# A change to a kernel

A Trainium2 kernel in Tile for eight cores. Each change is traced through the code before it is run; then its result is given, and at the end why.

## The inputs

From the reference program:

~~~python
D_MODEL = 2048
BATCH = 1
SEQ = 256
DEPTH = 1
CHUNK = 64
PLE_DIM = 256
ATT_HEAD_DIM = 64
ATT_HEADS = D_MODEL // ATT_HEAD_DIM
ATT_KV_HEADS = ATT_HEADS // 8
WINDOW = 128
WIN_CHUNKS = WINDOW // CHUNK
ROPE_THETA = 10000.0
ATT_WIDTH = ATT_HEADS * ATT_HEAD_DIM
ATT_KV_WIDTH = ATT_KV_HEADS * ATT_HEAD_DIM
DN_KEY_DIM = 128
DN_VAL_DIM = 128
DN_HEADS = D_MODEL // DN_VAL_DIM
DN_QK_WIDTH = DN_HEADS * DN_KEY_DIM
DN_V_WIDTH = DN_HEADS * DN_VAL_DIM
DN_CONV_CH = 2 * DN_QK_WIDTH + DN_V_WIDTH
CONV_WIDTH = 4
D_FF = ((8 * D_MODEL + 3 * 256 - 1) // (3 * 256)) * 256
IN_SPLITS = (ATT_WIDTH, ATT_KV_WIDTH, ATT_KV_WIDTH, DN_QK_WIDTH, DN_QK_WIDTH, DN_V_WIDTH,
             DN_V_WIDTH, DN_HEADS, DN_HEADS, D_MODEL, D_MODEL)
IN_IS_VALUE = (False, False, True, False, False, True, False, False, False, False, False)
IN_WIDTH = sum(IN_SPLITS)
LN_EPS = 1e-5
RMS_EPS = 1e-6
L2_EPS = 1e-6
DEEPNORM_ALPHA = (2.0 * DEPTH) ** 0.25
~~~

The reference program's inputs, by name, type and shape, before any split over the cores:

~~~text
x: bfloat16 [1, 256, 2048]
p: bfloat16 [1, 1, 256, 256]
w_in: bfloat16 [1, 2048, 14880]
b_in: bfloat16 [1, 14880]
att_sinks: bfloat16 [1, 32]
dn_conv_w: bfloat16 [1, 4, 6144]
dn_a_log: bfloat16 [1, 16]
dn_dt_bias: bfloat16 [1, 16]
dn_norm_g: bfloat16 [1, 128]
w_br_att: bfloat16 [1, 2048, 2048]
w_br_dn: bfloat16 [1, 2048, 2048]
w_out: bfloat16 [1, 2048, 2048]
ln_mix_g: bfloat16 [1, 2048]
ln_mix_b: bfloat16 [1, 2048]
w_ffn_gate: bfloat16 [1, 2048, 5632]
w_ffn_up: bfloat16 [1, 2048, 5632]
w_ffn_down: bfloat16 [1, 5632, 2048]
w_ple_gate: bfloat16 [1, 2048, 2048]
b_ple_gate: bfloat16 [1, 2048]
w_ple_proj: bfloat16 [1, 256, 2048]
ln_ffn_g: bfloat16 [1, 2048]
ln_ffn_b: bfloat16 [1, 2048]
~~~

## The kernel

This version passes the check below. Parts that the changes do not touch are left out, as marked.

~~~python
from contextlib import ExitStack
import ml_dtypes
import numpy as np
import concourse.bass as bass
from concourse import mybir
F32 = mybir.dt.float32
BF = mybir.dt.bfloat16
ALU = mybir.AluOpType
AF = mybir.ActivationFunctionType
AX = mybir.AxisListType
ALPHA = 2.0**0.25
C8 = ("core_a", "core_b", "hbm")
AQ, AK, AV, DQ, DK, DV, DZ, DB, DA, GA, GB = (
    0, 2048, 2304, 2560, 4608, 6656, 8704, 10752, 10768, 10784, 12832)
def input_shard_spec():
    return {
        "att_sinks": (None, C8),
        "dn_a_log": (None, C8),
        "dn_dt_bias": (None, C8),
        "w_br_att": (None, None, C8),
        "w_br_dn": (None, None, C8),
        "w_out": (None, None, C8),
# ... lines 23 to 31 left out
CB = {}
def _consts():
    bf = ml_dtypes.bfloat16
    parts = []
    def put(name, a):
        a = np.asarray(a, np.float32)
        full = np.zeros((128, a.shape[1]), np.float32)
        if a.shape[0] == 64:
            a = np.concatenate([a, a], axis=0)
        full[: a.shape[0]] = a
        CB[name] = (sum(p.shape[1] for p in parts), a.shape[0], a.shape[1])
        parts.append(full)
    perm = np.zeros((128, 128))
    for m in range(128):
        if m % 64 < 32:
# ... lines 47 to 49 left out
    put("perm", perm)
    put("dupi", np.concatenate([np.eye(64), np.eye(64)], axis=1))
    put("dupp", np.concatenate([perm[:64, :64], perm[:64, :64]], axis=1))
    put("inv", np.full((8, 128), 1.0 / 2048))
    i = np.arange(64)
    for b in (1, 2, 4, 8, 16, 32):
        m = ((i[:, None] // b) % 2 == 0) & (i[None, :] // b == i[:, None] // b + 1)
        put("mask%d" % b, m)
    d = np.arange(128) % 32
    ang = np.arange(256, dtype=np.float32)[None, :] * (
        np.float32(10000.0) ** (-d.astype(np.float32) / 32.0))[:, None]
    put("cos", np.cos(ang))
    put("sin", np.sin(ang))
    ahi = np.float32(bf(2 * ALPHA))
    alo = np.float32(2 * ALPHA) - ahi
    put("ahi", np.eye(128) * ahi)
    put("alo", np.eye(128) * alo)
    cb = np.concatenate(parts, axis=1).astype(bf)
    u = (i[:, None] <= i[None, :]).astype(np.float32)
    ls = (i[:, None] > i[None, :]).astype(np.float32)
    cf = np.concatenate([u, ls, np.ones((64, 128), np.float32)], axis=1)
    e32 = np.zeros((128, 32), np.float32)
    e32[:32] = np.eye(32)
    cf = np.concatenate([np.concatenate([cf, cf], axis=0), e32], axis=1)
    i2 = np.concatenate([np.eye(64), np.eye(64)], axis=0)
    ci = np.concatenate([np.eye(128), np.ones((128, 128)), i2], axis=1).astype(bf)
    return cb, cf, ci
def kernel(tc, ins, outs):
    with ExitStack() as es:
        _kernel(tc, ins, outs, es)
def _kernel(tc, ins, outs, es_):
# ... lines 81 to 90 left out
    V, A, P, PE = nc.vector, nc.scalar, nc.gpsimd, nc.tensor
    def bc(ap, shape):
        return ap.to_broadcast(shape)
    enter = es_.enter_context
    wp = enter(tc.sbuf_pool(name="w", bufs=1))
# ... lines 96 to 98 left out
    def PS(shape, dt=F32, tag="a"):
        return pp.tile(shape, dt, name="ps" + tag, tag=tag, bufs={"c": 4, "f": 2, "a": 2}[tag])
    def S(shape, dt, name):
        return sp.tile(shape, dt, name=name)
    bA = gp.tile([128, 4096], BF, name="bA")
    G = gp.tile([128, 12288], BF, name="G")
    st_g = gp.tile([8, 2, 512], BF, name="st_g")
    fs_g = gp.tile([128, 2, 8, 2], F32, name="fs_g")
    cc = enter(tc.collective(
        replica_groups=[list(range(8))],
        shared_outs=[bA[:], G[:], st_g[:], fs_g[:]],
        sems=18,
    ))
    bA_att = bA[:].rearrange("p (r f) -> p r f", r=8)
    bA_h = bA[:].rearrange("p (a r f) -> p a r f", a=2, r=8)
    dnb = G[:, 0:4096].rearrange("p (a r f) -> p a r f", a=2, r=8)
    merb = G[:, 4096:8192].rearrange("p (a r f) -> p a r f", a=2, r=8)
    zb_g = (dnb[:, 0], bA_h[:, 0])
    act0 = G[:, 2048:8192].rearrange("p (r f) -> p r f", r=8)
    act1 = [G[:, o:o + 2048].rearrange("p (r f) -> p r f", r=8) for o in (8192, 10240)] + [bA_h[:, 1]]
    def scratch(i, dt, parts, a):
        v = G[0:parts, 8192 + i * 512:8192 + (i + 1) * 512]
        if dt == F32:
            v = v.bitcast(F32)
        return v.rearrange("p (a b) -> p a b", a=a)
    def scratch2(i):
        return G[:, 4096 + i * 256:4096 + (i + 1) * 256].rearrange("p (a b) -> p a b", a=4)
    si = iter(cc.sems)
    def gather(dst, src, pat="R p f -> S p R f"):
        sem = next(si)
        inc = cc.remote_dma_broadcast_einops(dst, src, remote_sem=sem, repeat=pat)
        cc.wait_inc(sem, inc, acquire=[dst])
    ep_ctx = tc.sbuf_pool(name="early", bufs=1)
    ea_ = ep_ctx.__enter__()
    def E(shape, dt, name, tag=None, bufs=None):
        kw = {} if tag is None else dict(tag=tag, bufs=bufs or 1)
        return ea_.tile(shape, dt, name=name, **kw)
    ci = S([128, 320], BF, "ci")
    A.dma_start(out=ci[:], in_=ci_d[:, :])
    cb = S([128, cb_np.shape[1]], BF, "cb")
    cf = S([128, 288], F32, "cf")
    nc.scalar.preload_act_table_set("natural_log_exp_and_others")
    wft = wp.tile([128, 16, 2, 256], BF, name="wft")
    xr = x.rearrange("(t p) c -> p t c", p=128)
    xsl = []
    for q in range(4):
        xs = wft[:, 2 * q:2 * q + 2].rearrange("p a z b -> p (a z b)").rearrange("p (t c) -> p t c", t=2)
        nc.sync.dma_start(out=xs, in_=xr[:, :, q * 512:(q + 1) * 512])
        xsl.append(xs)
    def C(name):
        o, p, n = CB[name]
        return cb[:p, o:o + n]
# ... lines 151 to 154 left out
    A.dma_start(out=rows1[0:8, :], in_=b_in[0, DQ:DB].rearrange("(s c) -> s c", s=4)[:, bass.ds(o256, 256)].rearrange("s (j c) -> s j c", j=2))
    A.dma_start(out=rows1[8:32, :],
                in_=ins["dn_conv_w"][0].rearrange("t (s c) -> (t s) c", s=3)[:, bass.ds(o256, 256)].rearrange("a (j c) -> a j c", j=2))
    bbias = S([32, 1], BF, "bbias")
    A.dma_start(out=bbias[:], in_=b_in[0, DB:DB + 32].rearrange("(p o) -> p o", o=1), allow_slow_non_contiguous=True)
    alog = S([128, 2], BF, "alog")
    A.dma_start(out=alog[:], in_=ins["dn_a_log"][:, :].to_broadcast([128, 2]))
    dtb = S([128, 2], BF, "dtb")
    A.dma_start(out=dtb[:], in_=ins["dn_dt_bias"][:, :].to_broadcast([128, 2]))
    A.dma_start(out=cf[:], in_=cf_d[:, :])
# ... lines 165 to 171 left out
    P.memset(qbd[:], 0.0)
    eps2 = S([128, 2], F32, "eps2")
    P.memset(eps2[:, 0:1], 4e-6 * 4e-6 * 128)
    ident, ones, idd = ci[:, 0:128], ci[:, 128:256], ci[:, 256:320]
    U, Ls, ones_f = cf[:, 0:64], cf[:, 64:128], cf[:, 128:256]
    xT = E([128, 16, 256], BF, "xT")
# ... lines 178 to 184 left out
    def wtile(cols, name):
        return wp.tile([128, 16, cols], BF, name=name, tag="w8", bufs=9)
    def wload(t, src, c0, n, pieces=1):
        r = src.rearrange("(k p) c -> p k c", p=128)
        st = 16 // pieces
        for i in range(pieces):
            nc.sync.dma_start(out=t[:, i * st:(i + 1) * st, c0:c0 + n], in_=r[:, i * st:(i + 1) * st, :])
    def wcols(base, n, mul=None):
        off = base + (o256 if mul is None else mul)
        return w_in[:, bass.ds(off, n)]
    wba = wp.tile([128, 16, 32], BF, name="wba")
# ... lines 196 to 205 left out
    wkv = wp.tile([128, 16, 128], BF, name="wkv")
# ... lines 207 to 230 left out
    wload(wbra, ins["w_br_att"][0], 0, 256)
    wbrd = wtile(256, "wbrd")
    wload(wbrd, ins["w_br_dn"][0], 0, 256)
    wpp = wp.tile([128, 2, 256], BF, name="wpp")
    nc.sync.dma_start(out=wpp[:], in_=ins["w_ple_proj"][0].rearrange("(k p) c -> p k c", p=128))
# ... lines 236 to 244 left out
    wload(wout, ins["w_out"][0], 0, 256)
    wfg, wfu = ins["w_ffn_gate"][0], ins["w_ffn_up"][0]
    wg01 = wtile(256, "wg01")
    wload(wg01, wfg[:, 0:256], 0, 256)
    wu01 = wtile(256, "wu01")
    wload(wu01, wfu[:, 0:256], 0, 256)
    pr1 = S([128, 32], F32, "pr1")
    tp = PS([128, 32], BF)
    PE.transpose(tp[:], rows1[:], ident[0:32, 0:32])
    V.tensor_copy(pr1[:], tp[:])
    def projF(w, pair):
        ps = PS([128, 2, 256], tag="f")
        for j in range(pair):
            for k in range(16):
                PE.matmul(ps[:, j, :], lhsT=w[:, k, j * 128:(j + 1) * 128], rhs=xT[:, k, :],
                          start=(k == 0), stop=(k == 15))
        return ps
    def ba_stage():
        bat = PS([32, 256])
        for k in range(16):
            PE.matmul(bat[:], lhsT=wba[:, k, :], rhs=xT[:, k, :], start=(k == 0), stop=(k == 15))
        A.activation(ba[:], bat[:], AF.Identity, bias=bbf[:])
        bap = PS([128, 4, 32])
        for h in range(2):
            for c in range(4):
                PE.matmul(bap[hp[h], c, :], lhsT=ba[:, c * 64:(c + 1) * 64], rhs=cf[0:32, 256:288], start=True, stop=True)
        for z in (1, 0):
            for h in range(2):
                V.tensor_copy(bal[hp[h], z], bap[hp[h], :, bass.ds(pid * 2 + (h + 16 * z), 1)].rearrange("p c o -> p (c o)"))
    hp = (slice(0, 64), slice(64, 128))
# ... lines 275 to 279 left out
    def M(i):
        return sm[:, i, :]
    def MB(i, n):
        return bc(sm[:, i, :].unsqueeze(2), [128, 4, n])
    ck = E([128, 2, 256], BF, "ck")
    cv = E([128, 2, 256], BF, "cv")
    cq = E([128, 2, 256], BF, "cq")
    def conv_stage(w, seg, dst):
        diag = E([128, 8, 128], BF, "diag", "diag", 2)
        for j in range(2):
# ... lines 290 to 292 left out
        ps = projF(w, 2)
# ... lines 294 to 301 left out
        V.scalar_tensor_tensor(out=dst[:], in0=th[:], scalar=1.0, in1=cp[:], op0=ALU.add, op1=ALU.mult)
# ... lines 303 to 309 left out
    V.tensor_scalar(out=M(0), in0=bal[:, 1], scalar1=adx[:, 1:2], scalar2=None, op0=ALU.add)
    A.activation(M(1), M(0), AF.Abs)
    A.activation(M(2), M(1), AF.Exp, scale=-1.0)
    ln_i = A.activation(M(3), M(2), AF.Ln, bias=1.0)
    V.scalar_tensor_tensor(out=M(4), in0=M(0), scalar=0.0, in1=M(3), op0=ALU.max, op1=ALU.add)
    V.tensor_scalar(out=M(5), in0=M(4), scalar1=ea[:], scalar2=-1.0, op0=ALU.mult, op1=ALU.mult)
# ... lines 316 to 322 left out
    P.tensor_tensor(out=gS, in0=bc(Ls.unsqueeze(1), [128, 4, 64]), in1=gb_, op=ALU.mult)
    P.tensor_tensor(out=gU, in0=bc(U.unsqueeze(1), [128, 4, 64]), in1=gb_, op=ALU.mult)
# ... lines 325 to 337 left out
    D = E([128, 4, 64], F32, "D")
# ... lines 339 to 348 left out
    V.tensor_scalar(out=M(7), in0=ssk[:], scalar1=4e-6, scalar2=None, op0=ALU.add)
    V.reciprocal(M(8), M(7))
    V.tensor_scalar(out=M(9), in0=M(6), scalar1=1.0, scalar2=0.5, op0=ALU.add, op1=ALU.mult)
    V.tensor_tensor(out=M(10), in0=M(9), in1=M(8), op=ALU.mult)
    V.tensor_tensor(out=D[:], in0=D[:], in1=MB(10, 64), op=ALU.mult)
# ... lines 354 to 358 left out
    N = E([128, 4, 64], BF, "N", "NP", 1)
    V.tensor_tensor(out=N[:], in0=gk[:], in1=D[:], op=ALU.mult)
# ... lines 361 to 364 left out
    def XTt(nm):
        return E([128, 4, 64], BF, nm, nm, 2)
    def mm8(ps, l, r):
        for h in range(2):
            for c in range(4):
                PE.matmul(ps[hp[h], c, :], lhsT=l[hp[h], c, :], rhs=r(h, c), start=True, stop=True)
    X_ = XTt("X")
    V.tensor_tensor(out=X_[:], in0=bc(idd.unsqueeze(1), [128, 4, 64]), in1=Nb[1], op=ALU.subtract)
    tps = PS([128, 4, 64], tag="c")
    mm8(tps, X_, lambda h, c: idd[hp[h], :])
    T_ = XTt("T")
    A.copy(T_[:], tps[:])
    for b in (2, 4, 8, 16, 32):
        zp = PS([128, 4, 64], tag="c")
        mm8(zp, Nb[b], lambda h, c: T_[hp[h], c, :])
        Z = E([128, 4, 64], BF, "Z", "Z", 2)
        A.copy(Z[:], zp[:])
        if b < 32:
            tp_ = PS([128, 4, 64], tag="c")
            mm8(tp_, X_, lambda h, c: Z[hp[h], c, :])
            T2 = XTt("T")
            V.tensor_tensor(out=T2[:], in0=T_[:], in1=tp_[:], op=ALU.subtract)
        xp = PS([128, 4, 64], tag="c")
        mm8(xp, Z, lambda h, c: X_[hp[h], c, :])
        X2 = XTt("X")
        V.tensor_tensor(out=X2[:], in0=X_[:], in1=xp[:], op=ALU.subtract)
        X_, T_ = X2, T2
    def tokT(src, dst):
        tpp = PS([128, 4, 128])
        for h in range(2):
            for c in range(4):
                PE.matmul(tpp[hp[h], c, :], lhsT=src[:, h, c * 64:(c + 1) * 64], rhs=ident, start=True, stop=True)
        A.copy(dst, tpp[:])
    V.tensor_scalar(out=M(11), in0=M(7), scalar1=0.25, scalar2=None, op0=ALU.mult)
    V.tensor_tensor(out=M(13), in0=M(10), in1=eg[:, 4:8], op=ALU.mult)
# ... lines 400 to 403 left out
    P.tensor_tensor(out=kTe, in0=kT, in1=bc(eg[:, 0:4].unsqueeze(2), [128, 4, 128]), op=ALU.mult)
    P.tensor_tensor(out=M(12), in0=M(11), in1=half[:], op=ALU.pow)
    P.tensor_tensor(out=kd[:], in0=kT, in1=MB(13, 128), op=ALU.mult)
    P.tensor_tensor(out=D[:], in0=D[:], in1=bc(U.unsqueeze(1), [128, 4, 64]), op=ALU.mult)
# ... lines 408 to 411 left out
    P.tensor_tensor(out=vTs, in0=vT, in1=MB(12, 128), op=ALU.mult)
    conv_stage(wdq, 0, cq)
    egr = E([128, 8, 64], BF, "egr")
    for h in range(2):
        erp = PS([128, 4, 64])
        PE.matmul(erp[:].rearrange("p a b -> p (a b)"), lhsT=ones_f[hp[h], :], rhs=gU[hp[h]].rearrange("p a b -> p (a b)"), start=True, stop=True)
        A.activation(egr[:, 4 * h:4 * h + 4, :], erp[:], AF.Exp)
    sqq = E([128, 2, 256], BF, "sqq")
    A.activation(sqq[:], cq[:], AF.Square, scale=float(np.sqrt(4e-6 * 128)))
    kq = PS([128, 4, 64])
    for h in range(2):
        for c in range(4):
            cs = slice(c * 64, (c + 1) * 64)
            PE.matmul(kq[hp[h], c, :], lhsT=ck[:, h, cs], rhs=cq[:, h, cs], start=True, stop=True)
    PT = E([128, 4, 64], BF, "PT", "NP", 1)
    V.tensor_tensor(out=PT[:], in0=kq[:], in1=D[:], op=ALU.mult)
    qd = E([128, 2, 4, 64], BF, "qd")
    P.tensor_tensor(out=qd[:].rearrange("p h c t -> p (h c) t"), in0=cq[:].rearrange("p h (c t) -> p (h c) t", c=4), in1=egr[:], op=ALU.mult)
# ... lines 430 to 432 left out
    up = PS([128, 4, 128], tag="c")
    mm8(wpz, X_, lambda h, c: kTe[hp[h], c, :])
    mm8(up, X_, lambda h, c: vTs[hp[h], c, :])
    A.mul(nw[:], wpz[:], -1.0)
    V.tensor_copy(u[:], up[:])
    Mt = E([128, 4, 128], BF, "Mt")
    Qe = E([128, 6, 64], BF, "Qe")
    Sf = E([128, 2, 128], F32, "Sf")
    Sb = E([128, 3, 2, 128], BF, "Sb")
    s1 = [PS([128, 3, 128], tag="c") for _ in range(2)]
    for h in range(2):
        PE.matmul(s1[h][:, 0, :], lhsT=kd[hp[h], 0, :], rhs=u[hp[h], 0, :], start=True, stop=True)
        for c in (1, 2):
            PE.matmul(s1[h][:, c, :], lhsT=nw[hp[h], c, :], rhs=kd[hp[h], c, :], start=True, stop=True)
    for h in range(2):
        V.tensor_copy(Sb[:, 0, h, :], s1[h][:, 0, :])
        A.copy(Mt[:, h:4:2, :], s1[h][:, 1:3, :])
    sps = [PS([128, 128], tag="c") for _ in range(2)]
    for h in range(2):
        PE.matmul(sps[h][:], lhsT=kd[hp[h], 1, :], rhs=u[hp[h], 1, :], start=True, stop=False)
        PE.matmul(sps[h][:], lhsT=Mt[:, h, :], rhs=Sb[:, 0, h, :], start=False, stop=True)
    A.copy(Sf[:, 0, :], s1[0][:, 0, :])
    A.copy(Sf[:, 1, :], s1[1][:, 0, :])
    for h in range(2):
        V.scalar_tensor_tensor(out=Sb[:, 1, h, :], in0=Sf[:, h, :], scalar=dch[:, h * 4 + 1:h * 4 + 2], in1=sps[h][:], op0=ALU.mult, op1=ALU.add)
    for h in range(2):
        V.scalar_tensor_tensor(out=Sf[:, h, :], in0=Sf[:, h, :], scalar=dch[:, h * 4 + 1:h * 4 + 2], in1=sps[h][:], op0=ALU.mult, op1=ALU.add)
    qp = [PS([128, 3, 64]) for _ in range(2)]
    for h in range(2):
        for c in (1, 2, 3):
            PE.matmul(qp[h][:, c - 1, :], lhsT=nw[hp[h], c, :], rhs=PT[hp[h], c, :], start=True, stop=True)
        V.tensor_tensor(out=Qe[:, h:6:2, :], in0=qp[h][:], in1=qd[:, h, 1:4, :], op=ALU.add)
    sps2 = [PS([128, 128], tag="c") for _ in range(2)]
    for h in range(2):
        PE.matmul(sps2[h][:], lhsT=kd[hp[h], 2, :], rhs=u[hp[h], 2, :], start=True, stop=False)
        PE.matmul(sps2[h][:], lhsT=Mt[:, 2 + h, :], rhs=Sb[:, 1, h, :], start=False, stop=True)
    for h in range(2):
        V.scalar_tensor_tensor(out=Sb[:, 2, h, :], in0=Sf[:, h, :], scalar=dch[:, h * 4 + 2:h * 4 + 3], in1=sps2[h][:], op0=ALU.mult, op1=ALU.add)
    pr2 = S([128, 44], F32, "pr2")
    tp = PS([128, 44], BF)
    PE.transpose(tp[:], rows2[:], ident[0:44, 0:44])
    V.tensor_copy(pr2[:], tp[:])
    def flat(t):
        return t[:].rearrange("p a b -> p (a b)")
    psq = projF(waq, 2)
    qs = E([128, 2, 256], BF, "qs")
    for j in range(2):
        A.activation(qs[:, j, :], psq[:, j, :], AF.Identity, bias=pr2[:, j:j + 1])
    pskv = PS([128, 256], tag="f")
    for k in range(16):
        PE.matmul(pskv[:], lhsT=wkv[:, k, :], rhs=xT[:, k, :], start=(k == 0), stop=(k == 15))
    kvb = E([128, 256], BF, "kvb")
    A.activation(kvb[:], pskv[:], AF.Identity, bias=pr2[:, 2:3])
    krp = PS([128, 2, 256])
    PE.matmul(krp[:, 0, :], lhsT=C("dupi")[0:64], rhs=kvb[0:64, :], start=True, stop=True)
# ... lines 488 to 496 left out
    t3 = G[:, 11776:12288].rearrange("p (a b) -> p a b", a=2)
    co = CB["cos"][0]
    V.tensor_tensor(out=t3, in0=krp[:], in1=cb[:, co:co + 512].rearrange("p (a b) -> p a b", a=2), op=ALU.mult)
    V.tensor_tensor(out=kr[:], in0=t3[:, 0], in1=t3[:, 1], op=ALU.add)
    V.tensor_tensor(out=t1, in0=qs[:], in1=bc(C("cos").unsqueeze(1), [128, 2, 256]), op=ALU.mult)
    rp = PS([128, 2, 256])
    PE.matmul(rp[:].rearrange("p a b -> p (a b)"), lhsT=C("perm"), rhs=qs[:].rearrange("p a b -> p (a b)"), start=True, stop=True)
    V.tensor_tensor(out=t2, in0=rp[:], in1=bc(C("sin").unsqueeze(1), [128, 2, 256]), op=ALU.mult)
    for hh in range(2):
        ps_ = slice(hh * 64, hh * 64 + 64)
        V.tensor_tensor(out=qbd[ps_, :, :, hh, :], in0=t1[ps_].rearrange("p j (c t) -> p j c t", c=4),
                        in1=t2[ps_].rearrange("p j (c t) -> p j c t", c=4), op=ALU.add)
    sinkf = E([128, 2], F32, "sinkf")
    V.tensor_copy(sinkf[:], sink[:])
    mine_att = S([128, 2, 256], BF, "mine_att")
    op_ = PS([128, 2, 256], tag="c")
    zbb = S([128, 4], F32, "zbb")
    V.tensor_scalar(out=zbb[:, 0:2], in0=pr1[:, 6:8], scalar1=0.5, scalar2=None, op0=ALU.mult)
    V.tensor_scalar(out=zbb[:, 2:4], in0=pr1[:, 6:8], scalar1=pr2[:, 7:8], scalar2=None, op0=ALU.mult)
    zps = projF(wdz, 2)
    zb = E([128, 2, 256], F32, "zb")
    zt = E([128, 2, 256], F32, "zt", "th", 1)
    for j in range(2):
        A.activation(zt[:, j, :], zps[:, j, :], AF.Tanh, scale=0.5, bias=zbb[:, j:j + 1])
        zb_i = A.activation(zb[:, j, :], zps[:, j, :], AF.Identity, scale=pr2[:, 7:8], bias=zbb[:, 2 + j:3 + j])
    zg = E([128, 2, 256], F32, "zg")
    V.scalar_tensor_tensor(out=zg[:], in0=zt[:], scalar=1.0, in1=zb[:], op0=ALU.add, op1=ALU.mult)
    scps, nms, sms, pbs = [], [], [], []
    for j in range(2):
        scp = PS([128, 4, 128], tag="c")
        for c in range(4):
            k0 = max(0, (c - 1) * 64)
            n = 64 if c == 0 else 128
            PE.matmul(scp[:, c, 0:n], lhsT=qbd[:, j, c].rearrange("p a b -> p (a b)"), rhs=kr[:, k0:k0 + n], start=True, stop=True)
        scps.append(scp)
    with tc.issue_after(zb_i.ins):
        lnexp_i = A.preload_act_table_set("natural_log_exp_and_others")
    mine_dn = [S([128, 2, 128], BF, "mine_dn%d" % i) for i in range(2)]
    for hf in range(2):
        ts = slice(hf * 128, hf * 128 + 128)
        osq = E([128, 2, 128], BF, "osq", "osq", 2)
        ops = [PS([128, 128], tag="c") for _ in range(2)]
        for h in range(2):
            for c in (2 * hf, 2 * hf + 1):
                d_ = ops[h][:, (c % 2) * 64:(c % 2) * 64 + 64]
                PE.matmul(d_, lhsT=u[hp[h], c, :], rhs=PT[hp[h], c, :], start=True, stop=(c == 0))
                if c:
                    PE.matmul(d_, lhsT=Sb[:, c - 1, h, :], rhs=Qe[:, (c - 1) * 2 + h, :], start=False, stop=True)
            A.activation(osq[:, h], ops[h][:], AF.Square, scale=float(np.sqrt(4.0 / 128)))
        rp = PS([128, 2, 128])
        PE.matmul(rp[:], lhsT=ones, rhs=osq[:], start=True, stop=False)
        PE.matmul(rp[:], lhsT=ones, rhs=sqq[:, :, ts], start=False, stop=True)
        rs = E([128, 2, 128], F32, "rs", "rs", 1)
        with tc.issue_after(lnexp_i.ins):
            A.activation(rs[:], rp[:], AF.Ln, bias=eps2[:, 0:1])
            dn_i = A.activation(rs[:], rs[:], AF.Exp, scale=-0.5)
        V.tensor_tensor(out=rs[:], in0=rs[:], in1=zg[:, :, ts], op=ALU.mult)
        for h in range(2):
            V.tensor_tensor(out=mine_dn[hf][:, h], in0=rs[:, h], in1=ops[h][:], op=ALU.mult)
        gather(dnb[:, hf], mine_dn[hf][:].rearrange("p a b -> p (a b)"))
    def gated(dst, src, gate):
        P.tensor_copy(dst[:, 0, 0:1], gate)
        nc.sync.dma_start(out=dst, in_=src.rearrange("(k p) c -> p k c", p=128))
    gated(wft[:, :, 1], wfu[:, 448:704], mine_dn[1][:, 1, 127:128])
    for j in range(2):
        mx = E([128, 4], F32, "mx%d" % j)
        V.tensor_reduce(out=mx[:, 1:4], in_=scps[j][:, 1:4, :], axis=AX.X, op=ALU.max)
        V.tensor_reduce(out=mx[:, 0:1], in_=scps[j][:, 0, 0:64], axis=AX.X, op=ALU.max)
        nm = E([128, 4], F32, "nm%d" % j)
        V.tensor_scalar(out=nm[:], in0=mx[:], scalar1=0.125, scalar2=sinkf[:, j:j + 1], op0=ALU.mult, op1=ALU.max)
        V.tensor_scalar(out=nm[:], in0=nm[:], scalar1=-1.0, scalar2=None, op0=ALU.mult)
        nms.append(nm)
    for j in range(2):
        es = E([128, 4, 128], F32, "es", "f2", 2)
        sume = E([128, 4], F32, "sume%d" % j)
        esk = E([128, 4], F32, "esk%d" % j)
        A.activation(esk[:], nms[j][:], AF.Exp, bias=sinkf[:, j:j + 1])
        for c in range(4):
            n = 64 if c == 0 else 128
            es_i = A.activation(es[:, c, 0:n], scps[j][:, c, 0:n], AF.Exp, scale=0.125, bias=nms[j][:, c:c + 1], accum_out=sume[:, c:c + 1])
        V.tensor_tensor(out=sume[:], in0=sume[:], in1=esk[:], op=ALU.add)
        V.reciprocal(sume[:], sume[:])
        pb = E([128, 4, 128], BF, "pb", "pb", 2)
        for c in range(4):
            n = 64 if c == 0 else 128
            V.tensor_scalar(out=pb[:, c, 0:n], in0=es[:, c, 0:n], scalar1=sume[:, c:c + 1], scalar2=None, op0=ALU.mult)
        pbs.append(pb)
    for j in range(2):
        pT = E([128, 4, 128], BF, "pT", "pT", 2)
        ptp = PS([128, 4, 128], BF)
        for c in range(4):
            n = 64 if c == 0 else 128
            PE.transpose(ptp[0:n, c, :], pbs[j][:, c, 0:n], ident)
        V.tensor_copy(pT[:, 1:4, :], ptp[:, 1:4, :])
        V.tensor_copy(pT[0:64, 0, :], ptp[0:64, 0, :])
        for c in range(4):
            n = 64 if c == 0 else 128
            for hh in range(2):
                PE.matmul(op_[hh * 64:hh * 64 + 64, j, c * 64:(c + 1) * 64], lhsT=vw[0:n, max(0, c - 1), :],
                          rhs=pT[0:n, c, hh * 64:hh * 64 + 64], start=True, stop=True)
    V.tensor_copy(mine_att[:], op_[:])
    gather(bA_att, flat(mine_att))
    gts = []
    hb = S([128, 4], F32, "hb")
    V.tensor_scalar(out=hb[:], in0=pr2[:, 3:7], scalar1=0.5, scalar2=None, op0=ALU.mult)
    def merge_gate(gi, w):
        gps = projF(w, 2)
        gt = S([128, 2, 256], F32, "gt%d" % gi)
        for j in range(2):
            i_ = A.activation(gt[:, j, :], gps[:, j, :], AF.Tanh, scale=0.5, bias=hb[:, gi * 2 + j:gi * 2 + j + 1])
        gts.append(gt)
        return i_
    gated(wft[:, :, 0], wfg[:, 448:704], mine_att[:, 1, 255:256])
    with tc.issue_after(dn_i.ins), tc.issue_after(es_i.ins):
        merge_gate(0, wga)
        gt_i = merge_gate(1, wgb)
    xoT = S([128, 2, 256], BF, "xoT")
    P.tensor_copy(xoT[:], xT[:, bass.ds(pid * 2, 2), :])
    ptp2 = PS([128, 2, 256], BF)
    for j in range(2):
        for t in range(2):
            PE.transpose(ptp2[:, j, t * 128:(t + 1) * 128], pls[:, t, j * 128:(j + 1) * 128], ident)
    plT = E([128, 2, 256], BF, "plT")
    A.copy(plT[:], ptp2[:])
    plp = PS([128, 2, 256])
    for t in range(2):
        for k in range(2):
            PE.matmul(plp[:, t, :], lhsT=plT[:, k, t * 128:(t + 1) * 128], rhs=wpp[:, k, :], start=(k == 0), stop=(k == 1))
# ... lines 625 to 628 left out
    def L(shape, dt, name, tag=None, bufs=None):
        kw = {} if tag is None else dict(tag=tag, bufs=bufs or 1)
        return lt_.tile(shape, dt, name=name, **kw)
    eps4 = 4e-5
    dum = L([128, 2], F32, "dum")
    with tc.issue_after(gt_i.ins):
        ln1_i = A.preload_act_table_set("natural_log_exp_and_others")
    eps4t = L([128, 1], F32, "eps4t")
    P.memset(eps4t[:], eps4)
    mact = [L([128, 768], BF, "mact0"), L([128, 768], BF, "mact1")]
    for m_ in mact:
        P.memset(m_[64:128, 640:768], 0.0)
    def contract(wt, src, tag):
        ps = PS([128, 2, 128], tag=tag)
        for j in range(2):
            for k in range(16):
                PE.matmul(ps[:, j, :], lhsT=wt[:, k, j * 128:(j + 1) * 128],
                          rhs=src(k), start=(k == 0), stop=(k == 15))
        return ps
    m2 = L([128, 2, 256], F32, "m2")
    for hf in range(2):
        ts = slice(hf * 128, hf * 128 + 128)
        ydp = contract(wbrd, lambda k: dnb[:, hf, k // 2, (k % 2) * 128:(k % 2 + 1) * 128], "f")
        V.scalar_tensor_tensor(out=m2[:, :, ts], in0=gts[1][:, :, ts], scalar=1.0, in1=ydp[:], op0=ALU.add, op1=ALU.mult)
        yap = contract(wbra, lambda k: bA_att[:, k // 2, (k % 2) * 256 + hf * 128:(k % 2) * 256 + hf * 128 + 128], "f")
        m1 = L([128, 2, 128], F32, "m1", "m1", 2)
        mer = L([128, 2, 128], BF, "mer", "mer", 2)
        V.scalar_tensor_tensor(out=m1[:], in0=gts[0][:, :, ts], scalar=1.0, in1=yap[:], op0=ALU.add, op1=ALU.mult)
        mer_i = V.tensor_tensor(out=mer[:], in0=m1[:], in1=m2[:, :, ts], op=ALU.add)
        gather(merb[:, hf], flat(mer))
    with tc.issue_after(mer_i.ins):
        V.tensor_copy(wft[:, :, 1, 0:64], wft[:, :, 1, 192:256])
    zm = L([128, 2, 2, 128], BF, "zm")
    hT = L([128, 16, 256], BF, "hT")
    ho = L([128, 2, 256], BF, "ho")
    rstd, nb = [], []
    def z_mm(hf):
        return contract(wout, lambda k: merb[:, hf, k // 2, (k % 2) * 128:(k % 2 + 1) * 128], "f")
    def z_out(hf, mxp):
        ts = slice(hf * 128, hf * 128 + 128)
        for j in range(2):
            V.scalar_tensor_tensor(out=zm[:, hf, j], in0=xoT[:, j, ts], scalar=2 * ALPHA, in1=mxp[:, j], op0=ALU.mult, op1=ALU.add)
        gather(zb_g[hf], zm[:, hf].rearrange("p a b -> p (a b)"))
    def st_stage(hf):
        zsq = L([128, 2, 128], BF, "zsq", "zsq", 2)
        for j in range(2):
            A.activation(zsq[:, j], zm[:, hf, j], AF.Square)
        stp = PS([1, 256])
        for j in range(2):
            PE.matmul(stp[:, 0:128], lhsT=ones[:, 0:1], rhs=zm[:, hf, j], start=(j == 0), stop=(j == 1))
        for j in range(2):
            PE.matmul(stp[:, 128:256], lhsT=ones[:, 0:1], rhs=zsq[:, j], start=(j == 0), stop=(j == 1))
        sth = L([1, 512], BF, "sth%d" % hf)
        V.tensor_copy(sth[:, 0:256], stp[:])
        V.tensor_tensor(out=sth[:, 256:512], in0=stp[:], in1=sth[:, 0:256], op=ALU.subtract)
        gather(st_g[:, hf], sth[:], "R p f -> S (R p) f")
    def ln_stage(hf):
        rep = PS([128, 2, 128])
        inv = C("inv")
        PE.matmul(rep[:].rearrange("p a b -> p (a b)"), lhsT=inv, rhs=st_g[:, hf, 0:256], start=True, stop=False)
        i_ = PE.matmul(rep[:].rearrange("p a b -> p (a b)"), lhsT=inv, rhs=st_g[:, hf, 256:512], start=False, stop=True)
        msq = L([128, 128], F32, "msq", "msq", 2)
        var = L([128, 128], F32, "var", "var", 2)
        r_ = L([128, 128], F32, "rstd%d" % hf)
        n_ = L([128, 128], F32, "nb%d" % hf)
        with tc.issue_after(ln1_i.ins):
            A.activation(msq[:], rep[:, 0], AF.Square)
        V.tensor_tensor(out=var[:], in0=rep[:, 1], in1=msq[:], op=ALU.subtract)
        V.tensor_scalar(out=var[:], in0=var[:], scalar1=0.0, scalar2=None, op0=ALU.max)
        A.activation(var[:], var[:], AF.Ln, bias=eps4t[:])
        e_ = A.activation(r_[:], var[:], AF.Exp, scale=-0.5)
        n_i = V.scalar_tensor_tensor(out=n_[:], in0=rep[:, 0], scalar=-1.0, in1=r_[:], op0=ALU.mult, op1=ALU.mult)
        rstd.append(r_)
        nb.append(n_)
        return i_, e_
    def norm(dst, src, hf, grow, brow):
        def jv(t):
            return t[:].unsqueeze(1).to_broadcast([128, 2, 128])
        a = L([128, 2, 128], F32, "lna", "lna", 3)
        V.tensor_tensor(out=a[:], in0=src, in1=jv(rstd[hf]), op=ALU.mult)
        i_ = V.tensor_tensor(out=a[:], in0=a[:], in1=jv(nb[hf]), op=ALU.add)
        A.activation(dst[:, 0, hf * 128:(hf + 1) * 128], a[:, 0, :], AF.Identity, scale=pr2[:, grow:grow + 1], bias=pr2[:, brow:brow + 1])
        if hf == 0 and grow < 40:
            A.activation(dst[:, 1, hf * 128:(hf + 1) * 128], a[:, 1, :], AF.Identity, scale=pr2[:, grow + 1:grow + 2], bias=pr2[:, brow + 1:brow + 2])
        else:
            P.tensor_scalar(out=dst[:, 1, hf * 128:(hf + 1) * 128], in0=a[:, 1, :], scalar1=pr2[:, grow + 1:grow + 2], scalar2=pr2[:, brow + 1:brow + 2], op0=ALU.mult, op1=ALU.add)
        return i_
    z_out(0, z_mm(0))
    st_stage(0)
    mx1 = z_mm(1)
    rep0_i, _ = ln_stage(0)
    nr_i = norm(hT[:, 0:2, :], zb_g[0][:, 0, :], 0, 8, 24)
    with tc.issue_after(nr_i.ins), tc.issue_after(rep0_i.ins):
        z_out(1, mx1)
        st_stage(1)
    wu23 = wtile(256, "wu23")
    gated(wu23[:], wfu[:, 256:512], zm[:, 1, 1, 127:128])
    wg23 = wtile(256, "wg23")
    gated(wg23[:], wfg[:, 256:512], zm[:, 1, 1, 127:128])
    for r in range(1, 8):
        norm(hT[:, 2 * r:2 * r + 2, :], zb_g[0][:, r, :], 0, 8 + 2 * r, 24 + 2 * r)
    rep1_i, e1_i = ln_stage(1)
    with tc.issue_after(e1_i.ins):
        tanh_i = A.preload_act_table_set("exp_and_others")
    wpg = wtile(256, "wpg")
    A.copy(wpg[:, 0, 0:1], rstd[1][:, 0:1])
    nc.sync.dma_start(out=wpg[:], in_=ins["w_ple_gate"][0].rearrange("(k p) c -> p k c", p=128))
    wdr = ins["w_ffn_down"][0].rearrange("(r f) c -> r f c", r=8)
    wd4h = wp.tile([128, 2, 8, 256], BF, name="wd4h", tag="w8", bufs=9)
    wdl = []
    for js in ((0, 1), (2, 3)):
        w = wp.tile([128, 2, 8, 256], BF, name="wd%d" % js[0], tag="w8", bufs=9)
        for n, j in enumerate(js):
            A.copy(w[:, n, 0, 0:1], rstd[1][:, 0:1])
            nc.sync.dma_start(out=w[:, n], in_=wdr[:, j * 128:(j + 1) * 128].rearrange("r p c -> p r c"))
            wdl.append(w[:, n])
    A.copy(wd4h[:, 0, 0, 0:1], rstd[1][:, 0:1])
    nc.sync.dma_start(out=wd4h[:, 0], in_=wdr[:, 512:640].rearrange("r p c -> p r c"))
    nc.sync.dma_start(out=wd4h[0:64, 1], in_=wdr[:, 640:704].rearrange("r p c -> p r c"))
    wdl.append(wd4h[:, 0])
    def pair_out(v, dst):
        v4 = v.rearrange("p (t z) f -> p t z f", t=2)
        th = L([128, 2, 128], F32, "fth", "fth", 2)
        A.activation(th[:], v4[:, :, 0, :], AF.Tanh, scale=0.5)
        s_ = L([128, 2, 128], F32, "fs", "fs", 2)
        V.scalar_tensor_tensor(out=s_[:], in0=th[:], scalar=1.0, in1=v4[:, :, 0, :], op0=ALU.add, op1=ALU.mult)
        V.tensor_tensor(out=dst.rearrange("p (a b) -> p a b", a=2), in0=s_[:], in1=v4[:, :, 1, :], op=ALU.mult)
    def last_out(v, dst):
        ub = L([64, 128], F32, "ub", "ub", 2)
        A.copy(ub[:], v[64:128, 2, :])
        g2 = v[:, 0:3:2, :]
        th = L([128, 2, 128], F32, "fth", "fth", 2)
        A.activation(th[:], g2, AF.Tanh, scale=0.5)
        s_ = L([128, 2, 128], F32, "fs", "fs", 2)
        V.scalar_tensor_tensor(out=s_[:], in0=th[:], scalar=1.0, in1=g2, op0=ALU.add, op1=ALU.mult)
        V.tensor_tensor(out=dst[:, 0:128], in0=s_[:, 0, :], in1=v[:, 1, :], op=ALU.mult)
        V.tensor_tensor(out=dst[0:64, 128:256], in0=s_[0:64, 1, :], in1=ub[:], op=ALU.mult)
    groups = [
        [(0, 128, wg01, 0, 0), (0, 128, wu01, 0, 1), (0, 128, wg01, 128, 2), (0, 128, wu01, 128, 3)],
        [(0, 128, wg23, 0, 0), (0, 128, wu23, 0, 1), (0, 128, wg23, 128, 2), (0, 128, wu23, 128, 3)],
        [None, None, None],
    ]
    def ffn_mm(bank, grp, n, k, hf):
        if grp < 2:
            p0, m_, w, c0, slot = groups[grp][n]
            lhsT = w[:, k, c0:c0 + m_]
        else:
            lhsT = wft[:, k, n, 64:192] if n < 2 else wft[:, k].rearrange("p z c -> p (z c)")[:, 192:320]
        PE.matmul(bank[:, n, :], lhsT=lhsT, rhs=hT[:, k, hf * 128:(hf + 1) * 128],
                  start=(n == 0 and k == 0), stop=(k == 15), skip_group_check=True)
    banks = [PS([128, 4, 128], tag="c") for _ in range(3)]
    def h0(ks, grps):
        for k in ks:
            for grp in grps:
                for n in range(len(groups[grp])):
                    ffn_mm(banks[grp], grp, n, k, 0)
    h0(range(6), (0, 2))
    with tc.issue_after(rep1_i.ins):
        h0(range(6, 16), (0, 2))
        h0(range(16), (1,))
    for r in range(8):
        norm(hT[:, 2 * r:2 * r + 2, :], zb_g[1][:, r, :], 1, 8 + 2 * r, 24 + 2 * r)
    for hf in range(2):
        norm(ho[:], zm[:, hf], hf, 40, 42)
    pair_out(banks[0][:], mact[0][:, 0:256])
    last_out(banks[2][:], mact[0][:, 512:768])
    pair_out(banks[1][:], mact[0][:, 256:512])
    gather(act0, mact[0][:])
    for grp in range(3):
        bank = PS([128, 4, 128], tag="f" if grp < 2 else "c")
        for n in range(len(groups[grp])):
            for k in range(16):
                ffn_mm(bank, grp, n, k, 1)
        (pair_out if grp < 2 else last_out)(bank[:], mact[1][:, grp * 256:(grp + 1) * 256])
        gather(act1[grp], mact[1][:, grp * 256:(grp + 1) * 256])
    for t in range(2):
        pgp = PS([128, 256])
        for k in range(16):
            PE.matmul(pgp[:], lhsT=hT[:, k, t * 128:(t + 1) * 128], rhs=wpg[:, k, :], start=(k == 0), stop=False)
        PE.matmul(pgp[:], lhsT=ones[0:1, :], rhs=bpg[:], start=False, stop=True)
        pth = L([128, 256], F32, "pth%d" % t)
        pth_i = A.activation(pth[:], pgp[:], AF.Tanh, scale=0.5)
        if t:
            with tc.issue_after(pth_i.ins):
                ln2_i = A.preload_act_table_set("natural_log_exp_and_others")
        ple = L([128, 256], F32, "ple%d" % t)
        with (tc.issue_after(last_v.ins) if t else ExitStack()):
            V.scalar_tensor_tensor(out=ple[:], in0=pth[:], scalar=1.0, in1=ppj[:, t], op0=ALU.add, op1=ALU.mult)
        dps = PS([128, 256], tag="f")
        first = True
        for j in range(2):
            for nm_ in ("ahi", "alo"):
                PE.matmul(dps[:, j * 128:(j + 1) * 128], lhsT=ho[:, j, t * 128:(t + 1) * 128], rhs=C(nm_),
                          start=first, stop=False, skip_group_check=True)
                first = False
        parts = []
        for f in range(6):
            for r in range(8):
                a_ = act0[:, r, f * 128:(f + 1) * 128] if t == 0 else act1[f // 2][:, r, (f % 2) * 128:(f % 2 + 1) * 128]
                if f < 5:
                    parts.append((a_, wdl[f][:, r, :]))
                else:
                    parts.append((a_[0:64], wd4h[0:64, 1, r, :]))
        for n, (a_, w_) in enumerate(parts):
            PE.matmul(dps[:], lhsT=a_, rhs=w_, start=False, stop=(n == len(parts) - 1), skip_group_check=True)
        with (tc.issue_after(last_v.ins) if t else ExitStack()):
            yf = L([128, 256], F32, "yf%d" % t)
            fst = L([128, 2], F32, "fst%d" % t)
            ysq = L([128, 256], F32, "ysq%d" % t)
            V.tensor_tensor(out=yf[:], in0=dps[:], in1=ple[:], op=ALU.add)
            V.tensor_reduce(out=fst[:, 0:1], in_=yf[:], axis=AX.X, op=ALU.add)
        A.activation(ysq[:], yf[:], AF.Square, scale=float(np.sqrt(2048.0)), accum_out=fst[:, 1:2])
        gather(fs_g[:, t], fst[:])
        tot = L([128, 2], F32, "tot%d" % t)
        V.tensor_reduce(out=tot[:], in_=fs_g[:, t].rearrange("p r s -> p s r"), axis=AX.X, op=ALU.add)
        l2 = L([128, 4], F32, "l2%d" % t)
        V.scalar_tensor_tensor(out=l2[:, 0:1], in0=tot[:, 0:1], scalar=tot[:, 0:1], in1=tot[:, 1:2], op0=ALU.mult, op1=ALU.subtract)
        V.tensor_scalar(out=l2[:, 1:2], in0=l2[:, 0:1], scalar1=-1.0 / 2048**2, scalar2=0.0, op0=ALU.mult, op1=ALU.max)
        with (tc.issue_after(ln2_i.ins) if t else ExitStack()):
            if t:
                A.activation(l2[:, 1:2], l2[:, 1:2], AF.Ln, bias=eps4t[:])
                A.activation(l2[:, 2:3], l2[:, 1:2], AF.Exp, scale=-0.5)
            else:
                P.tensor_tensor(out=l2[:, 1:2], in0=l2[:, 1:2], in1=eps4t[:], op=ALU.add)
                P.tensor_tensor(out=l2[:, 2:3], in0=l2[:, 1:2], in1=nhalf[:, 0:1], op=ALU.pow)
        V.tensor_scalar(out=l2[:, 3:4], in0=tot[:, 0:1], scalar1=1.0 / 2048, scalar2=None, op0=ALU.mult)
        yn = L([128, 256], BF, "yn%d" % t)
        V.scalar_tensor_tensor(out=yf[:], in0=yf[:], scalar=l2[:, 3:4], in1=lng[:], op0=ALU.subtract, op1=ALU.mult)
        last_v = V.scalar_tensor_tensor(out=yn[:], in0=yf[:], scalar=l2[:, 2:3], in1=lnb[:], op0=ALU.mult, op1=ALU.add)
        for (a, b) in ((0, 64), (64, 128)) if t else ((0, 128),):
            gather(bA_h[a:b, t], yn[a:b, :])
            nc.sync.dma_start(out=out[t * 128 + a:t * 128 + b, :], in_=bA_h[a:b, t].rearrange("p r c -> p (r c)"))
~~~

## The check

Each version is built for the chip and then run in the instruction-level simulator with its race detector on. The run must end, and the outputs must be finite and agree with the reference within bounds. A version can fail by a data race, a semaphore race, a deadlock, NaN or inf, wrong values, a read of memory that it has not written, or a refusal by the build. The simulator fills memory that was never written with NaN and refuses most reads of bytes that still belong to an earlier tile. Tile gives a tile its slot at its first write; tiles of one tag take their slots in the order in which the code first writes them, while other ready work may be reordered; a deadlock over slots is found when the kernel is built. The race detector takes semaphore waits and drains, with what follows from them, as order. Queue order serves between TensorE's matmuls and transposes, except in the row-tile case below; on another engine it does not order a compute instruction's write after an earlier compute instruction's read, whatever the distance. It also counts as data races, when nothing orders them, two engines on one PSUM bank and 32-partition quadrant, reads included; two matmuls from different row tiles of one tiling mode into one bank and quadrant; and two Pool instructions in which different Q7 cores both read or both write the same 16 partitions, the cores being counted from each operand's start partition. A wait on an engine's compute instruction covers its earlier compute instructions. Most reads of SBUF or PSUM bytes last written under another tensor's name are refused, padding included.

## Change 1, to the kernel above

~~~diff
--- before.py
+++ after.py
@@ -111,9 +111,9 @@
     ))
     bA_att = bA[:].rearrange("p (r f) -> p r f", r=8)
     bA_h = bA[:].rearrange("p (a r f) -> p a r f", a=2, r=8)
-    dnb = G[:, 0:4096].rearrange("p (a r f) -> p a r f", a=2, r=8)
+    dn_g = G[:, 0:4096].rearrange("p (r f) -> p r f", r=8)
     merb = G[:, 4096:8192].rearrange("p (a r f) -> p a r f", a=2, r=8)
-    zb_g = (dnb[:, 0], bA_h[:, 0])
+    zb_g = (G[:, 0:2048].rearrange("p (r f) -> p r f", r=8), bA_h[:, 0])
     act0 = G[:, 2048:8192].rearrange("p (r f) -> p r f", r=8)
     act1 = [G[:, o:o + 2048].rearrange("p (r f) -> p r f", r=8) for o in (8192, 10240)] + [bA_h[:, 1]]
     def scratch(i, dt, parts, a):
@@ -509,7 +509,6 @@
     sinkf = E([128, 2], F32, "sinkf")
     V.tensor_copy(sinkf[:], sink[:])
     mine_att = S([128, 2, 256], BF, "mine_att")
-    op_ = PS([128, 2, 256], tag="c")
     zbb = S([128, 4], F32, "zbb")
     V.tensor_scalar(out=zbb[:, 0:2], in0=pr1[:, 6:8], scalar1=0.5, scalar2=None, op0=ALU.mult)
     V.tensor_scalar(out=zbb[:, 2:4], in0=pr1[:, 6:8], scalar1=pr2[:, 7:8], scalar2=None, op0=ALU.mult)
@@ -531,33 +530,30 @@
         scps.append(scp)
     with tc.issue_after(zb_i.ins):
         lnexp_i = A.preload_act_table_set("natural_log_exp_and_others")
-    mine_dn = [S([128, 2, 128], BF, "mine_dn%d" % i) for i in range(2)]
-    for hf in range(2):
-        ts = slice(hf * 128, hf * 128 + 128)
-        osq = E([128, 2, 128], BF, "osq", "osq", 2)
-        ops = [PS([128, 128], tag="c") for _ in range(2)]
-        for h in range(2):
-            for c in (2 * hf, 2 * hf + 1):
-                d_ = ops[h][:, (c % 2) * 64:(c % 2) * 64 + 64]
-                PE.matmul(d_, lhsT=u[hp[h], c, :], rhs=PT[hp[h], c, :], start=True, stop=(c == 0))
-                if c:
-                    PE.matmul(d_, lhsT=Sb[:, c - 1, h, :], rhs=Qe[:, (c - 1) * 2 + h, :], start=False, stop=True)
-            A.activation(osq[:, h], ops[h][:], AF.Square, scale=float(np.sqrt(4.0 / 128)))
-        rp = PS([128, 2, 128])
-        PE.matmul(rp[:], lhsT=ones, rhs=osq[:], start=True, stop=False)
-        PE.matmul(rp[:], lhsT=ones, rhs=sqq[:, :, ts], start=False, stop=True)
-        rs = E([128, 2, 128], F32, "rs", "rs", 1)
-        with tc.issue_after(lnexp_i.ins):
-            A.activation(rs[:], rp[:], AF.Ln, bias=eps2[:, 0:1])
-            dn_i = A.activation(rs[:], rs[:], AF.Exp, scale=-0.5)
-        V.tensor_tensor(out=rs[:], in0=rs[:], in1=zg[:, :, ts], op=ALU.mult)
-        for h in range(2):
-            V.tensor_tensor(out=mine_dn[hf][:, h], in0=rs[:, h], in1=ops[h][:], op=ALU.mult)
-        gather(dnb[:, hf], mine_dn[hf][:].rearrange("p a b -> p (a b)"))
+    mine_dn = S([128, 2, 256], BF, "mine_dn")
+    osq = E([128, 2, 256], BF, "osq")
+    ops = [PS([128, 256], tag="c") for _ in range(2)]
+    for h in range(2):
+        for c in range(4):
+            d_ = ops[h][:, c * 64:c * 64 + 64]
+            PE.matmul(d_, lhsT=u[hp[h], c, :], rhs=PT[hp[h], c, :], start=True, stop=(c == 0))
+            if c:
+                PE.matmul(d_, lhsT=Sb[:, c - 1, h, :], rhs=Qe[:, (c - 1) * 2 + h, :], start=False, stop=True)
+        A.activation(osq[:, h], ops[h][:], AF.Square, scale=float(np.sqrt(4.0 / 128)))
+    rp = PS([128, 2, 256])
+    PE.matmul(rp[:], lhsT=ones, rhs=osq[:], start=True, stop=False)
+    PE.matmul(rp[:], lhsT=ones, rhs=sqq[:], start=False, stop=True)
+    rs = E([128, 2, 256], F32, "rs")
+    with tc.issue_after(lnexp_i.ins):
+        A.activation(rs[:], rp[:], AF.Ln, bias=eps2[:, 0:1])
+        dn_i = A.activation(rs[:], rs[:], AF.Exp, scale=-0.5)
+    V.tensor_tensor(out=rs[:], in0=rs[:], in1=zg[:], op=ALU.mult)
+    for h in range(2):
+        V.tensor_tensor(out=mine_dn[:, h], in0=rs[:, h], in1=ops[h][:], op=ALU.mult)
+    gather(dn_g, flat(mine_dn))
     def gated(dst, src, gate):
-        P.tensor_copy(dst[:, 0, 0:1], gate)
+        P.tensor_copy(dst[0:gate.shape[0], 0, 0:1], gate)
         nc.sync.dma_start(out=dst, in_=src.rearrange("(k p) c -> p k c", p=128))
-    gated(wft[:, :, 1], wfu[:, 448:704], mine_dn[1][:, 1, 127:128])
     for j in range(2):
         mx = E([128, 4], F32, "mx%d" % j)
         V.tensor_reduce(out=mx[:, 1:4], in_=scps[j][:, 1:4, :], axis=AX.X, op=ALU.max)
@@ -581,6 +577,7 @@
             n = 64 if c == 0 else 128
             V.tensor_scalar(out=pb[:, c, 0:n], in0=es[:, c, 0:n], scalar1=sume[:, c:c + 1], scalar2=None, op0=ALU.mult)
         pbs.append(pb)
+    op_ = PS([128, 2, 256], tag="c")
     for j in range(2):
         pT = E([128, 4, 128], BF, "pT", "pT", 2)
         ptp = PS([128, 4, 128], BF)
@@ -606,7 +603,7 @@
             i_ = A.activation(gt[:, j, :], gps[:, j, :], AF.Tanh, scale=0.5, bias=hb[:, gi * 2 + j:gi * 2 + j + 1])
         gts.append(gt)
         return i_
-    gated(wft[:, :, 0], wfg[:, 448:704], mine_att[:, 1, 255:256])
+    gated(wft[:, :, 1], wfu[:, 448:704], mine_att[:, 1, 255:256])
     with tc.issue_after(dn_i.ins), tc.issue_after(es_i.ins):
         merge_gate(0, wga)
         gt_i = merge_gate(1, wgb)
@@ -648,7 +645,7 @@
     m2 = L([128, 2, 256], F32, "m2")
     for hf in range(2):
         ts = slice(hf * 128, hf * 128 + 128)
-        ydp = contract(wbrd, lambda k: dnb[:, hf, k // 2, (k % 2) * 128:(k % 2 + 1) * 128], "f")
+        ydp = contract(wbrd, lambda k: dn_g[:, k // 2, (k % 2) * 256 + hf * 128:(k % 2) * 256 + hf * 128 + 128], "f")
         V.scalar_tensor_tensor(out=m2[:, :, ts], in0=gts[1][:, :, ts], scalar=1.0, in1=ydp[:], op0=ALU.add, op1=ALU.mult)
         yap = contract(wbra, lambda k: bA_att[:, k // 2, (k % 2) * 256 + hf * 128:(k % 2) * 256 + hf * 128 + 128], "f")
         m1 = L([128, 2, 128], F32, "m1", "m1", 2)
@@ -656,12 +653,14 @@
         V.scalar_tensor_tensor(out=m1[:], in0=gts[0][:, :, ts], scalar=1.0, in1=yap[:], op0=ALU.add, op1=ALU.mult)
         mer_i = V.tensor_tensor(out=mer[:], in0=m1[:], in1=m2[:, :, ts], op=ALU.add)
         gather(merb[:, hf], flat(mer))
+        if hf == 0:
+            gated(wft[:, :, 0], wfg[:, 448:704], mer[:, 1, 127:128])
     with tc.issue_after(mer_i.ins):
         V.tensor_copy(wft[:, :, 1, 0:64], wft[:, :, 1, 192:256])
     zm = L([128, 2, 2, 128], BF, "zm")
     hT = L([128, 16, 256], BF, "hT")
     ho = L([128, 2, 256], BF, "ho")
-    rstd, nb = [], []
+    rstd, nb, sth = [], [], []
     def z_mm(hf):
         return contract(wout, lambda k: merb[:, hf, k // 2, (k % 2) * 128:(k % 2 + 1) * 128], "f")
     def z_out(hf, mxp):
@@ -678,10 +677,10 @@
             PE.matmul(stp[:, 0:128], lhsT=ones[:, 0:1], rhs=zm[:, hf, j], start=(j == 0), stop=(j == 1))
         for j in range(2):
             PE.matmul(stp[:, 128:256], lhsT=ones[:, 0:1], rhs=zsq[:, j], start=(j == 0), stop=(j == 1))
-        sth = L([1, 512], BF, "sth%d" % hf)
-        V.tensor_copy(sth[:, 0:256], stp[:])
-        V.tensor_tensor(out=sth[:, 256:512], in0=stp[:], in1=sth[:, 0:256], op=ALU.subtract)
-        gather(st_g[:, hf], sth[:], "R p f -> S (R p) f")
+        sth.append(L([1, 512], BF, "sth%d" % hf))
+        V.tensor_copy(sth[hf][:, 0:256], stp[:])
+        V.tensor_tensor(out=sth[hf][:, 256:512], in0=stp[:], in1=sth[hf][:, 0:256], op=ALU.subtract)
+        gather(st_g[:, hf], sth[hf][:], "R p f -> S (R p) f")
     def ln_stage(hf):
         rep = PS([128, 2, 128])
         inv = C("inv")
@@ -716,16 +715,14 @@
     z_out(0, z_mm(0))
     st_stage(0)
     mx1 = z_mm(1)
+    z_out(1, mx1)
+    st_stage(1)
     rep0_i, _ = ln_stage(0)
-    nr_i = norm(hT[:, 0:2, :], zb_g[0][:, 0, :], 0, 8, 24)
-    with tc.issue_after(nr_i.ins), tc.issue_after(rep0_i.ins):
-        z_out(1, mx1)
-        st_stage(1)
     wu23 = wtile(256, "wu23")
-    gated(wu23[:], wfu[:, 256:512], zm[:, 1, 1, 127:128])
+    gated(wu23[:], wfu[:, 256:512], sth[1][0:1, 511:512])
     wg23 = wtile(256, "wg23")
-    gated(wg23[:], wfg[:, 256:512], zm[:, 1, 1, 127:128])
-    for r in range(1, 8):
+    gated(wg23[:], wfg[:, 256:512], sth[1][0:1, 511:512])
+    for r in range(8):
         norm(hT[:, 2 * r:2 * r + 2, :], zb_g[0][:, r, :], 0, 8 + 2 * r, 24 + 2 * r)
     rep1_i, e1_i = ln_stage(1)
     with tc.issue_after(e1_i.ins):
@@ -782,9 +779,9 @@
             for grp in grps:
                 for n in range(len(groups[grp])):
                     ffn_mm(banks[grp], grp, n, k, 0)
-    h0(range(6), (0, 2))
+    h0(range(3), (0, 2))
     with tc.issue_after(rep1_i.ins):
-        h0(range(6, 16), (0, 2))
+        h0(range(3, 16), (0, 2))
         h0(range(16), (1,))
     for r in range(8):
         norm(hT[:, 2 * r:2 * r + 2, :], zb_g[1][:, r, :], 1, 8 + 2 * r, 24 + 2 * r)
~~~

### Trace

1. Hunks in order.
   - `dn_g` replaces `dnb`: same bytes `G[:, 0:4096]`, now rank-major, 512 wide. `zb_g[0]` becomes an explicit view of `G[:, 0:2048]`.
   - `op_` (PSUM tag "c") is created later.
   - The DeltaNet output loop over two halves becomes one pass: `ops` [128,256], `rp` [128,2,256], `osq`, `rs` and `mine_dn` full width, one gather instead of two.
   - `gated` copies `gate.shape[0]` partitions; the up-weight load waits on `mine_att`.
   - `ydp` reads `dn_g`.
   - The gate-weight load moves into the merge loop, behind `mer` of half 0.
   - `sth` becomes a list.
   - `z_out(1)` and `st_stage(1)` move ahead of `ln_stage(0)`; `wu23` and `wg23` are gated on `sth[1]`; the norm loop runs from 0.
   - `h0` splits at 3 instead of 6.

2. Layout of the merged gather. `flat(mine_dn)` puts head h, token t at h·256+t, and rank r lands at `dn_g[:, r, :]`. The reader takes `dn_g[:, k // 2, (k % 2) * 256 + hf * 128 ...]`. For k=0, hf=0: rank 0, columns 0:128, head 0. For k=7, hf=1: rank 3, columns 384:512, head 1, tokens 128:256. For k=15, hf=1: rank 7, columns 384:512. All stay below 512 and match `wbrd` row block k. `flat` is defined before `projF(waq, 2)`, so the name exists. Layout agrees.

3. `zb_g[0]`. The old `dnb[:, 0]` was the first 8·256 columns of G, rank-major. The new view is 2048 columns as 8 by 256, the same bytes. `norm` reads `zb_g[0][:, r, :]`, 256 columns, and the gather writes 256 per rank. Equal.

4. Semaphores. Calls to `gather` are now: dn 1, att 1, mer 2, z 2, st 2, act0 1, act1 3, fs 2, final 1+2, making 17. `sems=18`, so `next(si)` never runs out. Each gather still takes its own semaphore; none is shared.

5. PSUM banks. `ops` holds 256·4 = 1024 bytes in one bank; `rp` holds 512·4 = 2048 bytes, exactly one bank, with N=512 moving columns. In `ops[h]`, c=0 writes columns 0:64 with start and stop. c=1 starts columns 64:128, then accumulates. Does its start damage c=0? The Trainium skill's PSUM page says a first matmul clears bits, not data, over the bank. Column block 0 is already finished, and the c=1 pair is adjacent on the in-order tensor queue. c=3 writes 192:256 the same way. The two heads have separate tiles, so their different row tiles do not meet in a bank.

6. Tag "c" slots, four in all. Before the pass, `scps` holds two and `ops` takes the two that `sps2` leaves. `sps2` is released by the `Sb[:, 2, ...]` writes, which need none of the new tiles. `op_` is first written after `ops`, and needs one slot: `ops[0]` ends at the `mine_dn` multiply, `scps[0]` at the `es` activations. Neither depends on `op_`. `ptp` uses tag "a". No cycle there. ACT and Vector both read `ops[h]`, but the Vector multiply needs `rs`, hence `rp`, hence `osq`, so the two reads are ordered.

7. Activation and SBUF. `rs` takes `rp[:]` of equal shape, `zg[:]` is [128,2,256], and `sqq[:]` is the full square. Every one is written before. `osq` keeps 1024 bytes per partition, `mine_dn` keeps 1024, and `rs` grows from 1024 to 2048: 1 KiB of growth in the early pool. The total cannot be formed from the printed lines.

8. `gated`. With `mine_att[:, 1, 255:256]` the shape is 128 partitions, as before. With `sth[1][0:1, 511:512]` it is one partition, so `P.tensor_copy(dst[0:1, 0, 0:1], gate)` is legal, SBUF to SBUF in bf16 at partition 0. The following DMA writes all of `dst`, so the other 127 partitions hold weights before a matmul reads them. `sth[1]` exists because `st_stage(1)` now precedes the call. `mer[:, 1, 127:128]` is written by `mer_i` just above the call.

9. `wft` contents. Up columns 448:704 land in z=1; `V.tensor_copy(wft[:, :, 1, 0:64], wft[:, :, 1, 192:256])` comes after that DMA by data dependence. Gate columns land in z=0, before `ffn_mm` in code. The slice 192:320 of the flattened pair spans z=0 192:256 and z=1 0:64, both written. Closed.

10. Stage reorder. PE runs z_mm(1), the `stp` of half 1, then `rep` of half 0. `stp` 1 needs `zm` 1 (Vector) and `zsq` (ACT), neither of which needs `rep0`. Tag "a", two slots: stp0, stp1, rep0, rep1. rep0 takes stp0's slot once `sth[0]` is written. Across cores, `st_stage(1)` needs peers' `mer` of half 1, and no peer makes that wait for `st` 0. Pool: the `wu23` copy needs `sth[1]` and a "w8" slot. The visible "w8" tiles ahead are projection weights already consumed, so the norm work behind it on Pool is not trapped. Order of first writes in that tag stays wu23, wg23, wpg, wd0, wd2, wd4h.

11. `h0(range(3), ...)` reads `hT` rows k=0..2, from norms r=0 and 1; the rest follows `rep1_i`. The ranges 0:3 and 3:16 cover 16 k values, with `start` only at n=0, k=0 and `stop` at k=15. Group 1 runs 0:16 whole. Complete.

12. Reuse of G across cores. `zb_g[0]` covers `dn_g` ranks 0 to 3, both token halves. A core may send z half 0 once it has `mer` half 0 from all. Could a slow peer still be reading `dn_g[:, 0:4, ...]` for `ydp` of hf=1 when that write lands? With the old layout, z half 0 replaced only bytes whose last reader precedes `mer` half 0, so data dependence alone closed it. Now the data dependence does not: mer half 0 leaves before ydp half 1.

13. What else orders it? The gather goes through `tc.collective`, with G in `shared_outs`, and `remote_dma_broadcast_einops(dst, ...)` names the destination. A Tile collective has ready signals that its peers wait for. A signal tied to the destination would follow the receiver's local reads of `G[:, 0:2048]`, and the ydp matmuls of hf=1 come earlier in code than z_out(0). That orders the write. The body of the collective is not printed, so this close is strong but not certain. It would add a wait without a cycle: ydp of hf=1 needs only dn, att and local weights.

14. Weighing. Layout, PSUM groups, slots, semaphore count, gates and deadlock paths all close on printed lines. The riskiest new access is the remote write of z half 0 over `dn_g` ranks 0 to 3, closed by the ready signals behind `cc.remote_dma_broadcast_einops(dst, src, ...)`. If those did not cover the destination, a data race would be the first failure; the 1 KiB of SBUF growth ranks lower. The forecast is a pass.

Verdict before the run: it passes the check (chance of passing: 76 in 100).

### Result

The version failed with a data race.

~~~text
concourse.bass_interp.WorkerRaceCondition: Worker process crashed during simulation: 1 (exit code 1), 2 (exit code 1), 3 (exit code 1), 4 (exit code 1), 5 (exit code 1), 6 (exit code 1), 7 (exit code 1)
Worker 1 raised bass_rust.RaceCondition: Multi-core race on G_114: prior op issued by core 0, current op issued by core 7 (detected on core 0)
WRITE(G_114) without proper synchronization with prior op READ(G_114) which is core 0 PE instruction #1343, but this WRITE is only synchronized with core 0 PE instructions through #1295.
Prior Instruction I-1270 :  PE Matmult out=[dt.float32@psf_1246_set+128:[[256, 128], [1, 128]]] in=[dt.bfloat16@G_114_set+1920:[[12288, 128], [1, 128]], dt.bfloat16@wbrd_236_set+1920:[[4096, 128], [1, 128]]] start_tensor_calc=False stop_tensor_calc=False tile_size=(128, 128) tile_position=(0, 0) ldweights=False  layer=timed_kernel
Current Instruction I-1358 :  PL RemoteDMABroadcastHostgenTriggerAnt wait:S[DVE_88]>=125 out=[dt.bfloat16@G_114_set:[[12288, 128], [1, 2048]]] in=[dt.bfloat16@zm_1320_set:[[512, 128], [1, 256]]] contiguous_bytes=512 remote_sem=105 remote_sem_name=collective_4_88 local_sem_update=SyncUpdate(sync_type='semaphore', id=132, ant_name='DMAHOSTGEN1_88', update_mode='sem-add-imm', update_value=16, update_reg=None) src_stride_d=0 src_stride_i=262144 src_stride_j=0 dst_stride_s=512 dst_stride_i=262144 dst_stride_j=0 dim_i=128 dim_j=1 dst_shared=False cce=0 cce_dtype=0 replica_group_size=8 port_peer_only [cut]
Prior Instruction Traceback:
File "kernel.py", line 79, in kernel
_kernel(tc, ins, outs, es)
File "kernel.py", line 648, in _kernel
ydp = contract(wbrd, lambda k: dn_g[:, k // 2, (k % 2) * 256 + hf * 128:(k % 2) * 256 + hf * 128 + 128], "f")
File "kernel.py", line 642, in contract
PE.matmul(ps[:, j, :], lhsT=wt[:, k, j * 128:(j + 1) * 128],
~~~

## Trying a fix

Step 12 found this fault. In the message, core 7's write of z half 0 from `zm` to `G_114` covers columns 0:2048; core 0's PE instruction #1343 reads column 1920 (rank 3, head 1, half 1) for `ydp`, yet order reaches only #1295. No ready signal covers it.

~~~diff
--- before.py
+++ after.py
@@ -114,7 +114,7 @@
     dn_g = G[:, 0:4096].rearrange("p (r f) -> p r f", r=8)
     merb = G[:, 4096:8192].rearrange("p (a r f) -> p a r f", a=2, r=8)
-    zb_g = (G[:, 0:2048].rearrange("p (r f) -> p r f", r=8), bA_h[:, 0])
+    zb_g = (G[:, 8192:10240].rearrange("p (r f) -> p r f", r=8), bA_h[:, 0])
     act0 = G[:, 2048:8192].rearrange("p (r f) -> p r f", r=8)
-    act1 = [G[:, o:o + 2048].rearrange("p (r f) -> p r f", r=8) for o in (8192, 10240)] + [bA_h[:, 1]]
+    act1 = [G[:, o:o + 2048].rearrange("p (r f) -> p r f", r=8) for o in (0, 10240)] + [bA_h[:, 1]]
     def scratch(i, dt, parts, a):
         v = G[0:parts, 8192 + i * 512:8192 + (i + 1) * 512]
~~~

z half 0 now lands on early scratch, whose users should precede `mer` half 0 through both the DeltaNet and attention paths. `act1[0]` takes columns 0:2048 only after statistics of half 1, hence after every `ydp`. It no longer overwrites `zb_g[0]`. No space is added. The risk is an unprinted late reader of `scratch(0..3)`; it looks small. Chance of passing: 83 in 100.

The patched version passed the check.

The run bears out the cause and confirms that nothing left out still uses `G[:, 8192:10240]` too late, which the forecast could only guess; the patched version was not run on a chip. The patch cures the fault and gives up nothing of the change. The forecast's "It no longer overwrites `zb_g[0]`" is false: in the failing version the two views lay apart already. Offset 10240, swapped with `act1[1]`, looks open too.

## Why change 1 failed

The rule is the message's: a remote write needs an ordering chain from the receiver's earlier read. Before the change, `dnb[:, 0]` held only token half 0, so its readers preceded `mer` half 0. On a chip core 7's push needs a remote gather and 32 more matmuls first, so core 0's read may well be over by then, but nothing printed guarantees it (not run).

The trace in hindsight. Step 13 went wrong, and step 14 repeats its closing. Step 12 had found the exact hazard: "mer half 0 leaves before ydp half 1". Step 13 then closed it with "ready signals that its peers wait for", and called "That orders the write" after naming `shared_outs` and `dst`. It was assumed, not checked, that the signal covers the receiver's latest local reads of that destination.

The printed `gather` holds only `remote_dma_broadcast_einops` and `cc.wait_inc(sem, inc, acquire=[dst])`. The latter orders this core's own later accesses of `dst` behind arrival; it tells no sender that this core has finished reading. What was left is the data chain that step 12 had already run and found short.

Step 10 also calls the visible "w8" tiles ahead "already consumed", yet `wg01` and `wu01` carry that tag and are first read later, in `h0`; they hold two of the nine slots. The patched version met no deadlock there, and the 1 KiB of growth that step 7 left open did fit.

The other counts hold on a recount: 17 gathers against 18 semaphores, and `rs` growing from 1024 to 2048 bytes.

To carry over. When a remote push reuses bytes that its receivers read earlier, list the last local read of those bytes on each receiver and find the data, or another signal, that reaches the sender only after that read and that the push waits for. Do this again whenever a change moves the bytes or their readers. A `wait_inc` with `acquire=[dst]` does not supply that order.
